# A change to a kernel

A Trainium2 kernel in raw Bass. Each change is traced through the code before it is run; then its result is given, and at the end why.

## The inputs

From the reference program:

~~~python
D_MODEL = 1024
BATCH = 1
SEQ = 512
DEPTH = 2
N_A_LAYERS = DEPTH // 2
N_B_LAYERS = DEPTH - N_A_LAYERS
D_SSM = D_MODEL
SSM_GROUP = 16
N_GROUPS = D_SSM // SSM_GROUP
STATE = 64
N_HEADS = 16
HEAD_DIM = 64
D_ATT = N_HEADS * HEAD_DIM
D_FF = 2816
CONV_W = 3
Q_BLOCK = 128
EPS = 1e-6
DT_MIN = 1e-3
DT_MAX = 1e-1
CTX_LEN = 256
GRID_W = 64
ROPE_BASE = 10000.0
GQA_HEADS = 8
GQA_KV_HEADS = 2
GQA_HEAD_DIM = 64
MLA_HEADS = 8
MLA_Q_RANK = 256
MLA_KV_RANK = 128
MLA_NOPE_DIM = 64
MLA_ROPE_DIM = 32
MLA_V_DIM = 64
ATTN_WIDTH = GQA_HEADS * GQA_HEAD_DIM + MLA_HEADS * MLA_V_DIM
ATTN_SPLITS = (GQA_HEADS * GQA_HEAD_DIM, GQA_KV_HEADS * GQA_HEAD_DIM, GQA_KV_HEADS * GQA_HEAD_DIM,
               MLA_Q_RANK, MLA_KV_RANK, MLA_ROPE_DIM, ATTN_WIDTH)
ATTN_IN = (GQA_HEADS + 2 * GQA_KV_HEADS) * GQA_HEAD_DIM + MLA_Q_RANK + MLA_KV_RANK + MLA_ROPE_DIM + ATTN_WIDTH
HY_WIDTH = D_MODEL
HY_ORDER = 2
HY_SHORT = 3
HY_BANDS = 16
HY_EMB = 1 + 2 * HY_BANDS
HY_FFN = 64
def setup_inputs(seed=0):
    out = dict(first_inputs(seed))
    for name, value in second_inputs(seed + 1).items():
        if name != "x":
            out[name + "_2"] = value
    return out
def setup_inputs(seed=0):
    import zlib
    import numpy as np
    out = dict(_drawn_inputs(seed))
    spreads = {}
    factors = {'norm_mix': 5.403,
     'norm_ffn': 2.794,
     'norm_kv': 5.363,
     'norm_final': 2.871,
     'ssm_a_re': 8.0,
     'ssm_b_re': 3.208,
     'ssm_b_im': 3.172,
     'ssm_c_re': 3.218,
     'ssm_c_im': 3.164,
     'ffn_conv_b': 8.0,
     'ctx_2': 3.129,
     'ada_b_2': 4.483,
     'norm_w_2': 4.952,
     'attn_q_norm_2': 8.0,
     'attn_k_norm_2': 8.0,
     'mla_q_norm_2': 8.0,
     'mla_kv_norm_2': 8.0,
     'hy_conv_b_2': 21.495,
     'hy_ffn_b1_2': 4.393,
     'hy_ffn_b2_2': 3.472,
     'hy_freq_2': 8.0}
    for name, (base, spread) in spreads.items():
        noise = np.random.default_rng([zlib.crc32(name.encode()), seed]).standard_normal(out[name].shape)
        drawn = base * np.exp(spread * noise) if base else spread * noise
        out[name] = __import__('jax').numpy.asarray(drawn.astype(out[name].dtype))
    for name, factor in factors.items():
        out[name] = (out[name] * factor).astype(out[name].dtype)
    return out
~~~

## The kernel

This version passes the check below. Parts that the changes do not touch are left out, as marked.

~~~python
from contextlib import ExitStack
import numpy as np
import concourse.bass as bass
from concourse import mybir
ALU = mybir.AluOpType
ACT = mybir.ActivationFunctionType
AX = mybir.AxisListType
F32 = mybir.dt.float32
F32R = mybir.dt.float32r
P = 128
D = 1024
KT = D // P
L = 512
LC = 256
LA = LC + L
F = 2816
FT = F // P
# ... lines 18 to 24 left out
PANEL = 8 * 256
SLOTS = 4
HALF = KT * P
HALVES = 2 * FT + 3 * KT
BIG = 29760
# ... lines 30 to 46 left out
def build(nc, A, out):
    ctx = ExitStack()
    with ctx:
        def sb(name, w):
            return ctx.enter_context(nc.sbuf_tensor(name, [P, w], F32))
        def sem(name):
            return ctx.enter_context(nc.semaphore(name))
# ... lines 54 to 56 left out
        sq = sb("sq", 4 * L)
        rms = sb("rms", L)
# ... lines 59 to 62 left out
        with nc.sbuf_tensor("Hb", [P, KT * L], F32) as Hb, nc.sbuf_tensor("ring", [P, SLOTS * PANEL], F32) as ring, \
                nc.sbuf_tensor("big", [P, BIG], F32) as big:
            pass
        with nc.sbuf_tensor("h_hi", [P, KT * L], F32R) as h_hi, nc.sbuf_tensor("raw", [P, 4 * HALF], F32) as raw, \
                nc.sbuf_tensor("h_lo", [P, KT * L], F32R) as h_lo, nc.sbuf_tensor("f_hi", [P, FT * L], F32R) as f_hi, \
                nc.sbuf_tensor("f_lo", [P, FT * L], F32R) as f_lo, nc.sbuf_tensor("w_hi", [P, 2 * HALF], F32R) as w_hi, \
                nc.sbuf_tensor("w_lo", [P, 2 * HALF], F32R) as w_lo, \
                nc.sbuf_tensor("ffn_buf", [P, BIG - 2 * FT * L - 4 * HALF], F32) as ffn_buf:
            pass
        with nc.sbuf_tensor("fore", [P, KT * L + SLOTS * PANEL + 26624], F32), \
                nc.sbuf_tensor("tail", [P, BIG - 26624], F32R) as tail:
            pass
        ctx.enter_context(nc.sbuf_tensor("rest", [P, KT * L + SLOTS * PANEL + BIG], F32))
# ... lines 76 to 86 left out
        S = {n: sem(n) for n in (
            "consts_in", "x_in0", "x_in1", "x_in2", "x_in3", "ssm_in", "sq_ready", "sq_used", "h_ready", "x_ready",
            "dve_step", "act_step", "pool_step", "ssm_par_act", "ba_ready", "pw_ready", "hid_one", "d_in", "ada_in0",
            "ada_in1", "w_hi", "w_lo", "w_read", "h_raw", "yt_hi", "h_hi", "h_lo", "gate_hi", "ada_step",
            "ada_sums", "masks_ready", "ca_ready", "bbz_ready", "x_states", "k_diag", "t_zero", "t_in", "t_in_pool",
            "conv_base", "silu_ready", "ln_ready", "sp_raw", "cum_done", "s_lat",
# ... lines 93 to 106 left out
        def take(pe, key, bank=None, n=1, release=None):
            if bank is None:
                bank = turn[0] % 8
                turn[0] += 1
            for r in {last_release[b] for b in range(bank, bank + n)} - {None}:
                pe.wait_ge(*r)
            filled[bank] += 1
            if release is None:
                freed[bank] += 1
                release = (bank_free[bank], freed[bank])
            for b in range(bank, bank + n):
                last_release[b] = release
            assert key not in tile, key
            tile[key] = (bank, filled[bank], release)
            return psum[:, bank:bank + n, :] if n > 1 else psum[:, bank, :]
        def ps(key, n=1):
            b = tile[key][0]
            return psum[:, b:b + n, :] if n > 1 else psum[:, b, :]
        def full(key):
            return bank_full[tile[key][0]], tile[key][1]
        def free(key):
            return tile[key][2]
        def fills(ins, key):
            ins.then_inc(bank_full[tile[key][0]], 1)
        def frees(ins, key):
            ins.then_inc(bank_free[tile[key][0]], 1)
        slots_used, spectra_at = [SLOTS], []
        loads, occupant, loaded, ring_turn = [], [[] for _ in range(SLOTS)], [0] * SLOTS, [0]
        def panel(pe, src, kts, width=256):
            s = ring_turn[0] % slots_used[0]
            ring_turn[0] += 1
            loads.append([src, ring[:, s * PANEL:s * PANEL + kts * width], slot_full[s], occupant[s]])
            loaded[s] += 16
            pe.wait_ge(slot_full[s], loaded[s])
            return s, ring[:, s * PANEL:s * PANEL + kts * width].rearrange("p (k n) -> p k n", k=kts)
        def panel_done(s, after):
            occupant[s] = [after]
# ... lines 144 to 180 left out
        SPLIT_AT = {n: KT * i for i, n in enumerate(("ffn0", "kv", "mix1", "ffn1", "nw1"))}
# ... lines 182 to 191 left out
        def bigv(at, w):
            return big[:, at:at + w]
# ... lines 194 to 212 left out
        PTMP = bigv(P2 + 1024, 256).rearrange("p (r a g) -> p r a g", r=2, a=4)
# ... lines 214 to 217 left out
        HHI, HLO = (h[:, :].rearrange("p (k t) -> p k t", k=KT) for h in (h_hi, h_lo))
        FHI = f_hi[:, :].rearrange("p (k t) -> p k t", k=FT)
        FLO_T = f_lo[:, :].rearrange("p (k t) -> p k t", k=FT)
        LATE_HI, LATE_LO = (f_lo[:, at:at + KT * L].rearrange("p (k t) -> p k t", k=KT) for at in (3072, 3072 + KT * L))
        H_PARTS = {"ffn0": (LATE_HI, LATE_LO), "kv": (LATE_HI, LATE_LO), "mix1": (HHI, HLO), "ffn1": (HHI, HLO),
# ... lines 223 to 236 left out
        ADA_UP = FT - 2
# ... lines 238 to 270 left out
        HA = bigv(0, KT * LA).rearrange("p (k t) -> p k t", k=KT)
        XC = Hb[:, 0:KT * LC].rearrange("p (k t) -> p k t", k=KT)
# ... lines 273 to 283 left out
        VA = bigv(18176, 6 * P).rearrange("p (s n) -> p s n", s=6)
# ... lines 285 to 287 left out
        KA2 = bigv(25088, LA)
        CQ = bigv(25856, 2 * L).rearrange("p (k t) -> p k t", k=2)
        CKV = bigv(26880, LA)
        ROPE = bigv(27648, 4 * L).rearrange("p (a t) -> p a t", a=4)
        KPE = Hb[:, 0:LA]
# ... lines 293 to 329 left out
        def norm_src(name):
            if name == "ctx":
                return [XC[:, k, :] for k in range(KT)], LC, "ones", D
            if name[:2] == "q_":
                return [QA[:, int(name[2]), :]], L, "blk", HD
            if name == "kc":
                return [KA2[:, 0:LC]], LC, "blk", HD
            if name == "kl":
                return [KA2[:, LC:LA]], L, "blk", HD
            if name == "cq":
                return [CQ[:, k, :] for k in range(2)], L, "ones", 2 * P
            if name == "cc":
                return [CKV[:, 0:LC]], LC, "ones", P
            if name == "cl":
                return [CKV[:, LC:LA]], L, "ones", P
            return [X[:, k, :] for k in range(KT)], L, "ones", D
# ... lines 346 to 359 stand in the diff
            if name == "final":
                return rows_of("nw0")
            i, n = WIDE_NORMS.index(name), norm_src(name)[1]
            if name == "ctx":
                return scr[0:n // 4, 3 * L:3 * L + P]
            return rms[0:n // 4, (i % 2) * P:(i % 2 + 1) * P]
        SMALL_NORMS = ("q_0", "q_1", "q_2", "q_3", "kc", "kl", "cq", "cc", "cl")
        @block.tensor
        def _(pe):
            n_sq = [0]
            nh = [0]
            def keep_clock(n, bank=None):
                b = turn[0] % 8 if bank is None else bank
                if n and last_release[b]:
                    pe.wait_ge(*last_release[b])
                for _ in range(n):
                    pe.matmul(psum[:, b, 0:256], mat("ident"), mats[:, 0:256], start=True, stop=True)
            def sums(name, ks):
                o = take(pe, ("norm", name)) if ks[0] == 0 else ps(("norm", name))
                for k in ks:
                    pe.wait_ge(S["sq_ready"], n_sq[0] + 1)
                    n_sq[0] += 1
                    for j in range(4):
                        i = pe.matmul(o[32 * j:32 * j + 32, 0:P], SUM_COLS[:, k, :] if name == "nw0" else mat("ones")[:, 0:32],
                                      sq_of(name, k)[:, j * P:(j + 1) * P], start=k == 0, stop=k == KT - 1,
                                      skip_group_check=True)
                    if name in SPACED and k < KT - 1:
                        i.then_inc(S["sq_used"], 1)
                if ks[-1] == KT - 1:
                    fills(i, ("norm", name))
            def factor(name):
                def mid(t):
                    if t == 0:
                        sums(name, (KT - 1,))
                    if t == 1:
                        if name == "kv":
                            o = take(pe, ("rc", name))
                            pe.wait_ge(S["rn_ready"], WIDE_NORMS.index(name) + 1)
# ... lines 398 to 400 left out
            def norm(name):
                src, n, m, _ = norm_src(name)
                o = take(pe, ("norm", name))
                for k in range(len(src)):
                    pe.wait_ge(S["sq_ready"], n_sq[0] + 1)
                    n_sq[0] += 1
                    if name in WIDE_NORMS:
                        for j in range(n // P):
                            i = pe.matmul(o[32 * j:32 * j + 32, 0:P], mat("ones")[:, 0:32],
                                          sq_of(name, k)[:, j * P:(j + 1) * P], start=k == 0, stop=k == len(src) - 1, skip_group_check=True)
                    else:
                        i = pe.matmul(o[:, 0:n], mat(m), sq[:, (k % 4) * L:(k % 4) * L + n], start=k == 0,
                                      stop=k == len(src) - 1)
# ... lines 414 to 422 stand in the diff
                    at = 32 * j + 16 * (name == "nw0")
                    pick = mat("ident")[0:n // 4, at:at + 1].broadcast_to([n // 4, P])
                    i = pe.matmul(o[:, j * P:(j + 1) * P], pick, rows_of(name), start=True, stop=True)
                fills(i, key)
            def x_release(base, m):
                return None if base is None else (S["x_ready"], base + m + 1)
            def lin(name, w, nb, src, kts=KT, wait=None, n=L, ms=2, x_base=None, beside=None):
                for p_ in range(nb):
                    s, wp = panel(pe, w[p_][:, :], kts)
# ... lines 432 to 443 left out
            def h_wait(k):
                pe.wait_ge(S["h_ready"], nh[0] + k + 1)
            for nb in range(4):
                s, wp = panel(pe, A["ssm_w_in"][nb][:, :], KT)
                for jt in range(2):
                    key = ("u", nb, jt)
                    o = take(pe, key, bank=(2 + 2 * nb + jt) % 4)
                    for jj in range(2):
                        for k in range(KT):
                            if nb == 0 and jt == 0 and jj == 0:
                                h_wait(k)
                            t0 = (2 * jt + jj) * P
# ... lines 456 to 489 left out
            for t in range(8):
# ... lines 491 to 497 left out
                for r in range(2):
                    for g_ in range(4):
                        for gh in range(2):
                            c0 = (r * 4 + g_) * 64
# ... lines 502 to 547 left out
            def lin_split(key_of, w, tiles, hi_wait, lo_wait, beside=None, x_base=None, h=(HHI, HLO), mid=None):
# ... lines 549 to 568 left out
            def h_hi_wait(name):
                return lambda k: pe.wait_ge(S["h_hi"], SPLIT_AT[name] + k + 1)
            def h_lo_wait(name):
                return lambda k: pe.wait_ge(S["h_lo"], SPLIT_AT[name] + k + 1)
            enter_halves([full(("Y", 7))])
            lin_split(lambda t: ("glu", t), A["ssm_w_glu"], 16, lambda k: pe.wait_ge(S["yt_hi"], k + 1),
# ... lines 575 to 582 left out
            def ffn(l):
                sums(f"ffn{l}", range(KT - 1))
                def beside(t):
                    if t % 2 and 1 <= t // 2 <= ADA_UP:
                        ada_turn(ADA_UP1 * l + t // 2 - 1)
                lin_split(lambda t: (f"up{l}", t), A[f"ffn_w_up{l}"], 2 * FT, h_hi_wait(f"ffn{l}"), h_lo_wait(f"ffn{l}"), beside,
                          h=H_PARTS[f"ffn{l}"], mid=factor(f"ffn{l}"))
                for m in range(KT):
                    key = (f"down{l}", m)
                    o = take(pe, key, release=x_release(8 + 16 * l, m))
                    for kc in range(3):
# ... lines 594 to 605 left out
                        else:
                            fills(i, key)
                            half_read.append(full(key))
                    for j in ADA_DOWN[m - 1] if l == 0 and m else ():
                        ada_turn(j)
                    if m == 4:
# ... lines 612 to 620 stand in the diff
            lin_split(lambda t: ("k", t), A["kv_k"], 8, h_hi_wait("kv"), h_lo_wait("kv"), h=H_PARTS["kv"],
                      mid=factor("kv"), beside=lambda t: ada_turn(ADA_UP + 7) if t == 1 else None)
            for c in range(2):
                tiles = [take(pe, ("v", c, t)) for t in range(4)]
                for q in range(4):
                    hi, lo = half_panel(pe, A["kv_v"][4 * c + q][:, :], KT)
# ... lines 627 to 640 left out
            lin_split(lambda t: ("q", t), A["attn_w_q"], 8, h_hi_wait("mix1"), h_lo_wait("mix1"),
# ... lines 642 to 670 left out
            def cumulate(h):
# ... lines 672 to 683 left out
                for ready, sp in ((S["sp_hi"], SPH), (S["sp_lo"], SPL)):
                    pe.wait_ge(ready, 2 * h + 1)
# ... lines 686 to 696 left out
            def values(t, late):
                if t == 0 and not late:
                    for c in range(2):
                        for t_ in range(4):
                            pe.wait_ge(*free(("v", c, t_)))
# ... lines 702 to 721 left out
                    cumulate(h - 1)
            def o_wait(k):
                pe.wait_ge(*free(("o", k)))
            lin_split(lambda t: ("wo", t), A["attn_w_o"], 8, o_wait, o_wait, x_base=16, h=(LATE_HI, LATE_LO))
# ... lines 726 to 774 stand in the diff
            slots_used[0] = 2
            pe.wait_ge(S["qkv_ready"], len(SMALL_NORMS) + 1)
            for t in (4, 0, 1, 2, 3):
                key = ("rot", t)
                o = take(pe, key, bank=t)
                fills(pe.matmul(o, mat("rope"), QA[:, t, :] if t < 4 else KA2[:, LC:LA], start=True, stop=True), key)
            s, wp = panel(pe, A["mla_w_uq"][0][:, :], 2, width=1024)
# ... lines 782 to 792 left out
            s, wp = panel(pe, A["mla_w_ukv"][0][:, :], 1, width=1024)
# ... lines 794 to 803 left out
            def sm_scores(n):
# ... lines 805 to 813 left out
                if n == 32:
                    pe.wait_ge(S["q_pe_in"], 128)
                    for t in range(4):
                        pe.wait_ge(*free(("qm", t)))
                        for seg in range(2):
                            pe.wait_ge(*free(("km", t, seg)))
# ... lines 820 to 839 left out
            def sm_values(p_):
# ... lines 841 to 845 left out
                if p_ == 0:
                    pe.wait_ge(*free(("va", 1)))
# ... lines 848 to 873 left out
            def hidden(m):
                if m not in HID_BESIDE:
                    return
                i_ = HID_BESIDE.index(m)
                o = take(pe, ("hid", i_))
# ... lines 879 to 895 stand in the diff
            pe.wait_ge(S["first_ready"], 3)
            def filter_norm(u):
                key = ("nrm", u)
                o = take(pe, key)
# ... lines 900 to 902 left out
                fills(i, key)
# ... lines 904 to 952 left out
            def z_back(o_, hf):
                keys = [("y", o_, 4 * hf + c) for c in range(4)]
# ... lines 955 to 981 left out
                    z_back(*BACK_AT[t])
            enter_halves([full(("f", 1, 1, 3))])
            spectra_at.append(len(loads) + 4)
# ... lines 985 to 996 stand in the diff
                sp.dma_start(dst, src).then_inc(S[s], 16)
            put(SM[:, 0:3, :], A["ssm_a"][:, :, :], "ssm_in")
            put(cols[:, :], A["cols"][:, :], "cols_in")
            for i in range(2):
                put(X[:, 2 * i:2 * i + 2, :], A["x"][:, 2 * i:2 * i + 2, :], f"x_in{i}")
            for n, (src, dst, landed, after) in enumerate(loads):
# ... lines 1003 to 1014 left out
                sp.dma_start(dst, src).then_inc(landed, 16)
# ... lines 1016 to 1020 left out
        def _(act):
# ... lines 1022 to 1027 left out
            n_used, n_x = [0], [0]
            def norm(name, ready=None, then=None, mid=None):
                src, n, _, d = norm_src(name)
                if name in WIDE_NORMS:
                    act.preload_act_table_set("sqrt_and_others")
                if name in WIDE_NORMS[2:]:
                    act.wait_ge(*full(("rb", WIDE_NORMS[WIDE_NORMS.index(name) - 2])))
                for k, s in enumerate(src):
                    if ready:
                        ready(k)
                    if k >= 4:
                        act.wait_ge(S["sq_used"], n_used[0] + k - 3)
                    act.activation(sq[:, (k % 4) * L:(k % 4) * L + n], s, ACT.Square).then_inc(S["sq_ready"], 1)
                n_used[0] += len(src) - 1
                if then is not None:
                    split_hi(then)
                if mid is not None:
                    split_hi(mid)
                act.wait_ge(*full(("norm", name)))
                if name in WIDE_NORMS:
                    dst = rows_of(name)
                    o = ps(("norm", name))[0:n // 4, 0:P]
                else:
                    dst, o = rms[:, 0:n], ps(("norm", name))[:, 0:n]
                frees(act.activation(dst, o, ACT.Sqrt, bias=eps[0:o.shape[0], :], scale=1.0 / d), ("norm", name))
                if then is not None:
                    split_hi(then + 1)
            eps = small[:, 639:640]
            def x_wait(k):
                act.wait_ge(S["x_ready"], n_x[0] + k + 1)
            def evac(key, dst, src=None, func=ACT.Copy, **kw):
                act.wait_ge(*full(key))
                frees(act.activation(dst, ps(key) if src is None else src, func, **kw), key)
            def split_hi(n):
                act.wait_ge(raw_full[n % 4], 16 * (n // 4 + 1))
                for w in half_gate.get(n, []):
                    act.wait_ge(*w)
                if n >= 2:
                    act.wait_ge(*half_read[n - 2])
                w = half_width[n]
                act.activation(w_parts(n)[0], raw[:, (n % 4) * HALF:(n % 4) * HALF + w], ACT.Copy).then_inc(S["w_hi"], 1)
            def split_rows(name, ks):
                for k in ks:
                    act.wait_ge(S["h_raw"], k + 1)
                    act.activation(HHI[:, k, :], split_buf(name, k), ACT.Copy).then_inc(S["h_hi"], 1)
            def gained(name, k):
# ... lines 1074 to 1080 stand in the diff
                act.activation(sq_of(name, k), X[:, k, :], ACT.Square).then_inc(S["sq_ready"], 1)
# ... lines 1082 to 1089 stand in the diff
                n_x[0] += 8
                n_used[0] += 7 * (name in SPACED)
            def context_squares():
                act.wait_ge(S["ctx_in"], 16)
                for k in range(KT):
                    act.activation(sq_of("ctx", k), XC[:, k, :], ACT.Square).then_inc(S["sq_ready"], 1)
            def context_root():
                act.wait_ge(*full(("norm", "ctx")))
                frees(act.activation(rows_of("ctx"), ps(("norm", "ctx"))[0:LC // 4, 0:P], ACT.Sqrt,
                                     bias=eps[0:LC // 4, :], scale=1.0 / D), ("norm", "ctx"))
            act.wait_ge(S["ssm_in"], 16)
            act.activation(SM[:, 3, :], SM[:, 2, :], ACT.Exp).then_inc(S["ssm_par_act"], 1)
            def square_mix0(k):
                act.wait_ge(S[f"x_in{k // 2}"], 16)
                act.activation(sq_of("mix0", k).rearrange("p (t m) -> p m t", t=4),
                               X[:, k, :].rearrange("p (m t) -> p m t", t=4), ACT.Square).then_inc(S["sq_ready"], 1)
# ... lines 1106 to 1115 left out
            act.wait_ge(*full(("norm", "mix0")))
            frees(act.activation(rows_of("mix0"), ps(("norm", "mix0"))[:, 0:P], ACT.Sqrt, bias=eps, scale=1.0 / D),
                  ("norm", "mix0"))
            act.wait_ge(S["cols_in"], 16)
            act.activation(small[:, 616:632], cols[:, COLS["c"]:COLS["c"] + 16], ACT.Silu).then_inc(S["s_lat"], 1)
            for nb in range(4):
                for jt in range(2):
                    key = ("u", nb, jt)
                    act.wait_ge(*full(key))
                    if nb == 0 and jt == 0:
                        act.wait_ge(*free(("rb", "mix0")))
                    for jj in range(2):
                        v = ps(key)[:, jj * 256:jj * 256 + 256].rearrange("p (g h) -> p g h", g=16)
                        i = act.activation(UTM[:, 16 * nb:16 * nb + 16, 2 * jt + jj, :], v, ACT.Copy,
                                           scale=R4[:, 2 * jt + jj:2 * jt + jj + 1])
# ... lines 1131 to 1177 left out
            def ffn(l):
# ... lines 1179 to 1190 left out
                for m in range(FT):
# ... lines 1192 to 1194 left out
                    act.activation(CONVG[:, m % 2, :], ZR[:, m % 2, :], ACT.Identity,
                                   bias=col(f"conv{l}", 3 * FT + m), scale=col(f"conv{l}", 2 * FT + m)) \
# ... lines 1197 to 1201 left out
                    if m < FT - 1:
                        split_hi(n0 + 2 * m + 4)
                        split_hi(n0 + 2 * m + 5)
                gate_hi(FT - 2)
                silu(FT - 1)
                gate_hi(FT - 1)
                if l:
                    act.preload_act_table_set("sqrt_and_others")
                for n in range(n0 + 2 * FT + 2, n0 + HALVES):
# ... lines 1211 to 1221 stand in the diff
                for h in (2 * t, 2 * t + 1):
                    act.activation(KS[half(h), h, :], KQ[t % 2][half(h), :], ACT.Copy).then_inc(S["ks_hi"], 1)
            split_hi(HALVES_AT["k"])
            row("kv", 7)
            split_hi(HALVES_AT["k"] + 1)
            root("kv")
            for t in range(8):
                split_hi(HALVES_AT["k"] + t + 2)
# ... lines 1230 to 1240 left out
            def softplus(h):
# ... lines 1242 to 1251 left out
                for q, (lo, hi) in enumerate(SP_PARTS):
                    if h >= 1:
                        weights(h - 1, q)
                    act.activation(LN_[b][:, lo:hi], LN_[b][:, lo:hi], ACT.Ln, bias=1.0).then_inc(S["ln_ready"], 1)
# ... lines 1256 to 1273 left out
            row("ffn1", 6)
            split_hi(HALVES_AT["ffn1"] + 1)
            row("ffn1", 7)
            ffn(1)
            row("nw0", 7)
            root("nw0")
            for k in range(KT):
# ... lines 1281 to 1286 stand in the diff
                    act.activation(LAT_HI[k], HA[:, k, LC:LA], ACT.Copy).then_inc(S["lat_hi"], 1)
            lat_parts(range(4))
            for t in range(4):
                evac(("qa", t), QA[:, t, :])
                if t < 2:
                    lat_parts((2 * t + 4, 2 * t + 5))
# ... lines 1293 to 1323 stand in the diff
            def two_heads(key, first, second, n):
                act.wait_ge(*full(key))
                step(act.activation(first, ps(key)[0:64, 0:n], ACT.Copy))
                own()
                frees(act.activation(second, ps(key)[64:128, 0:n], ACT.Copy), key)
# ... lines 1329 to 1342 left out
            def sm_evac(n):
                if n >= 4:
                    act.wait_ge(*values_read(n - 4))
                for c in range(1 + (n % 2 == 0)):
                    evac(("pt", n, c), PT[n % 4][:, 3 * c:3 * c + 3, :],
                         src=ps(("pt", n, c))[:, 0:384].rearrange("p (s n) -> p s n", s=3))
# ... lines 1349 to 1355 left out
            for n in range(64 + 2):
# ... lines 1357 to 1362 left out
                if n in (45, 47):
                    split_hi(HALVES_AT["wo2"] + (n - 45) // 2)
            gated_hi(7)
            def hidden(i):
                act.wait_ge(S["arg_ready"], 2 + i)
                act.activation(HID[i][0:64, :], ARG[0:64, :], ACT.Sin).then_inc(S["hid_ready"], 1)
            for t in range(6):
# ... lines 1370 to 1382 stand in the diff
                    evac(("fs", u, f, a), scr[:, (a // 2) * 512:(a // 2) * 512 + 512])
            n0 = HALVES_AT["hy"]
            for u in range(4):
                if u == 3:
                    split_hi(n0)
                    split_hi(n0 + 1)
# ... lines 1389 to 1418 left out
            def z_hi(k):
                act.wait_ge(S["gate2"], k + 1)
                act.activation(H_PARTS["wo3"][0][k], Z0[:, k, :], ACT.Copy).then_inc(S["z_hi"], 1)
            for n in range(32):
                w, t = n // 8, n % 8
                split_hi(n0 + n + 2)
                if w < 3:
                    act.wait_ge(*full((f"z{w}", t)))
                    act.activation((Z0, Z1, Z2)[w][:, t, :], ps((f"z{w}", t)), ACT.Identity,
                                   bias=col("hyb", 8 * w + t), scale=col("hyw", 24 + 8 * w + t)) \
                        .then_inc(S["conv_base"], 1)
                else:
# ... lines 1431 to 1436 left out
                    evac(("zg", t), SILU_G[t % 2], func=ACT.Silu)
                if n in TURN_AT:
                    z_turn(*TURN_AT[n])
                if n in SPECTRUM_AT:
                    z_odd(SPECTRUM_AT[n])
                if n - 1 in TURN_AT:
                    z_skip(*TURN_AT[n - 1])
# ... lines 1444 to 1454 stand in the diff
            def step(i):
                i.then_inc(S["pool_step"], 1)
                steps[0] += 1
# ... lines 1458 to 1474 left out
            for hf in range(2):
                pool.dma_start(scr[16 * hf:16 * hf + 16, 0:GH], A["ssm_d"][:, hf * GH:(hf + 1) * GH]).then_inc(S["d_in"], 16)
# ... lines 1477 to 1515 left out
            def other_half(sig, h, dst, src):
                pool.dma_start(dst[half(h + 1), :], src[half(h), :]).then_inc(S[sig], 16)
# ... lines 1518 to 1553 left out
            for n in range(HALVES):
# ... lines 1555 to 1557 left out
                if n == 2 * FT + 5:
                    pool.wait_ge(*full(("up1", 2 * FT - 1)))
                    pool.dma_start(XC[:, :, :], A["ctx"][:, :, :]).then_inc(S["ctx_in"], 16)
            pool.wait_ge(S["x_ready"], 32)
            pool.wait_ge(*full(("norm", "nw0")))
            pool.dma_start(ROPE[:, :, :], A["rope"][:, :, :]).then_inc(S["rope_in"], 16)
            for n in range(HALVES_AT["lat"], HALVES_AT["wo2"]):
                split_lo(n)
            for a in range(2):
                own_, other = slice(64 * a, 64 * a + 64), slice(64 - 64 * a, 128 - 64 * a)
                for part, ready in ((KH, 2 * a + 1), (KL, 2 * a + 2)):
                    pool.wait_ge(S["k_split"], ready)
# ... lines 1570 to 1576 left out
            pool.wait_ge(*free(("kpe", 0)))
            pool.wait_ge(*free(("kpe", 1)))
            for h in range(8):
                pool.tensor_copy(KM[64:96, h, :], KPE[64:96, :]).then_inc(S["km_ready"], 1)
# ... lines 1581 to 1584 left out
            pool.dma_start(small[0:64, 0:128], A["hy_w12"][:, :]).then_inc(S["hid_in"], 16)
            pool.dma_start(EMB[0:33, :], A["emb"][:, :]).then_inc(S["hid_in"], 16)
# ... lines 1587 to 1591 left out
            pool.dma_start(W3[0:65, :], A["hy_w3"][:, :]).then_inc(S["w3_in"], 16)
            pool.dma_start(DEC[:, :, :], A["decay"][:, :, :]).then_inc(S["dec_in"], 16)
            for t in range(6):
                split_lo(HALVES_AT["wo2"] + t + 2)
            for t in range(8):
                pool.wait_ge(*full(("wo2", t)))
            pool.dma_start(DFT[:, :], A["dft"][:, :]).then_inc(S["dft_in"], 16)
# ... lines 1599 to 1617 left out
        def _(dve):
# ... lines 1619 to 1625 left out
            def inv_rms(name):
                _, n, _, _ = norm_src(name)
                dve.wait_ge(*free(("norm", name)))
                if name in WIDE_NORMS:
                    dve.reciprocal(rows_of(name), rows_of(name)).then_inc(S["rn_ready"], 1)
                    dve.wait_ge(*full(("rb", name)))
                    return ps(("rb", name))[:, 0:n]
# ... lines 1633 to 1636 left out
                frees(dve.tensor_copy(rms[:, 0:L], ps(("rb", name))), ("rb", name))
            def norm(name, gain, dst, shift=None, sig="h_ready"):
                src, n, _, _ = norm_src(name)
                r = inv_rms(name)
                for k, s in enumerate(src):
                    if shift is None:
                        STT(dst(k), s, gain(k), r, ALU.mult, ALU.mult).then_inc(S[sig], 1)
                    else:
                        step(STT(dst(k), s, gain(k), r, ALU.mult, ALU.mult))
                        if k:
                            dve.wait_ge(S["dve_step"], steps[0] - 1)
                            TS(dst(k - 1), dst(k - 1), shift(k - 1), None, ALU.add).then_inc(S[sig], 1)
                if shift is not None:
                    own()
                    TS(dst(k), dst(k), shift(k), None, ALU.add).then_inc(S[sig], 1)
# ... lines 1652 to 1681 left out
            for k in range(KT):
                dve.wait_ge(S[f"x_in{k // 2}"], 16)
                TS(H[:, k, :].rearrange("p (t m) -> p t m", t=4), X[:, k, :].rearrange("p (m t) -> p t m", t=4),
                   col("mix0", k), None, ALU.mult).then_inc(S["h_ready"], 1)
# ... lines 1686 to 1693 left out
            t1, t2 = PTMP[:, 0, :, :], PTMP[:, 1, :, :]
# ... lines 1695 to 1736 left out
            dve.wait_ge(*free(("norm", "mix0")))
            dve.reciprocal(rows_of("mix0"), rows_of("mix0")).then_inc(S["rn_ready"], 1)
# ... lines 1739 to 1745 left out
            dve.wait_ge(*full(("rb", "mix0")))
            frees(dve.tensor_copy(R4, ps(("rb", "mix0"))[:, 0:P:32]), ("rb", "mix0"))
# ... lines 1748 to 1787 left out
            def rest(name, k):
                hi, lo = H_PARTS[name]
                dve.wait_ge(S["h_hi"], SPLIT_AT[name] + k + 1)
# ... lines 1791 to 1891 left out
            def factor(name):
# ... lines 1893 to 1896 left out
                dve.wait_ge(*free(("rb", name)))
            def ffn(l):
# ... lines 1899 to 1931 left out
                def beside(m):
                    for j in ADA_DOWN[m - 2] if m > 1 else () if m else (ADA_UP - 2, ADA_UP - 1):
                        ada_reduce(j)
                    for j in ADA_DOWN[m]:
                        ada_sum(j)
                def finish(m):
                    if m == 0:
# ... lines 1939 to 1948 stand in the diff
                                     ALU.mult))
                            own()
                            TS(XC[:, k, :], XC[:, k, :], adac(0, 0, k, 1), None, ALU.add).then_inc(S["ctx_ready"], 1)
                add_x(f"down{l}", beside=finish if l else beside, factor=8 + 16 * l, then=None if l else "kv")
# ... lines 1953 to 2022 left out
            dve.wait_ge(*free(("norm", "nw0")))
            dve.reciprocal(rows_of("nw0"), rows_of("nw0")).then_inc(S["rn_ready"], 1)
            dve.wait_ge(*full(("rb", "nw0")))
            for k in range(KT):
                STT(HA[:, k, LC:LA], X[:, k, :], adac(0, 1, k), ps(("rb", "nw0")), ALU.mult, ALU.mult) \
                    .then_inc(S["lat_scaled"], 1)
            dve.wait_ge(*full(("rb", "final")))
# ... lines 2030 to 2032 left out
            for k in range(KT):
                dve.wait_ge(S["lat_hi"], k + 1)
                TT(LAT_LO[k], HA[:, k, LC:LA], LAT_HI[k].bitcast(F32), ALU.subtract).then_inc(S["lat_lo"], 1)
# ... lines 2036 to 2042 left out
            dve.wait_ge(S["qkv_ready"], len(SMALL_NORMS) + 1)
# ... lines 2044 to 2071 left out
            def rope_key():
                k_, turned = KPE[64:96, LC:LA], scr[64:96, 0:L]
                dve.wait_ge(*free(("kpe", 1)))
# ... lines 2075 to 2109 left out
            def gated_lo(t):
                dve.wait_ge(S["g_hi"], t + 1)
                dve.wait_ge(*full(("s", 31)))
                TT(HLO[:, t, :], G2[:, t, :], HHI[:, t, :].bitcast(F32), ALU.subtract).then_inc(S["g_lo"], 1)
# ... lines 2114 to 2145 left out
            def hidden(m):
                if m - 1 in HID_BESIDE:
                    hidden_arg(HID_BESIDE.index(m - 1))
                if m in (4, 6):
                    dve.wait_ge(S["w3_in"], 16)
                    for u in (m - 4, m - 3):
                        f, b, a = FORTH[u][0:65, :], BACKW[u][0:65, :], APART[u][0:65, :]
                        TT(a, f, b, ALU.subtract).then_inc(S["w3_mixed"], 1)
                        dve.wait_ge(S["w3_mixed"], 2 * u + 1)
                        TT(f, f, b, ALU.add).then_inc(S["w3_mixed"], 1)
                if m == 7:
                    dve.memset(EMB[0:65, 0:2 * P], 0.0).then_inc(S["first_ready"], 1)
                    dve.wait_ge(S["first_ready"], 1)
                    dve.wait_ge(S["hid_ready"], 2)
                    dve.wait_ge(S["hid_one"], 1)
                    for i, sign in enumerate((-1.0, 1.0)):
                        TS(FIRST[i][0:65, 0:1], HID[1][0:65, 0:1], sign, None, ALU.mult).then_inc(S["first_ready"], 1)
            dve.wait_ge(S["x_normed"], 8)
            add_x("wo2", lambda m: adac(0, 2, m), beside=hidden)
            dve.wait_ge(*free(("norm", "nw1")))
            dve.reciprocal(rows_of("nw1"), rows_of("nw1")).then_inc(S["rn_ready"], 1)
# ... lines 2167 to 2195 left out
            dve.wait_ge(*full(("rb", "nw1")))
            keep_r("nw1")
            dve.wait_ge(*free(("rb", "nw1")))
# ... lines 2199 to 2283 left out
            def z_rest(k):
                dve.wait_ge(S["z_hi"], k + 1)
                TT(H_PARTS["wo3"][1][k], Z0[:, k, :], H_PARTS["wo3"][0][k].bitcast(F32), ALU.subtract) \
                    .then_inc(S["z_lo"], 1)
# ... lines 2288 to 2317 left out
def _panels(w, width=256):
# ... lines 2319 to 2386 left out
    def paired(w, width=256):
# ... lines 2388 to 2450 left out
~~~

## The check

Each version is built for the chip and then run in the instruction-level simulator with its race detector on. The run must end, and the outputs must be finite and agree with the reference within bounds. A version can fail by a data race, a semaphore race, a deadlock, NaN or inf, wrong values, a read of memory that it has not written, or a refusal by the build. The simulator fills memory that was never written with NaN and refuses most reads of bytes that still belong to an earlier tile.

## Change 1, to the kernel above

~~~diff
--- before.py
+++ after.py
@@ -346,14 +346,12 @@
         R_RELEASE = {"final": ("x_normed", 8), "nw0": ("lat_scaled", 8), "ctx": ("ctx_ready", 8),
                      "final2": ("out_done", 8)}
         WIDE_NORMS = ("mix0", "ffn0", "kv", "ffn1", "ctx", "nw0", "nw1", "final2")
-        SPACED = ("kv", "nw0", "nw1", "final2")
+        SPACED = ("kv", "nw0")
         def sq_of(name, k):
             if name in ("mix0", "ffn0", "ffn1"):
                 return bigv(P1 + k * L, L)
             if name == "ctx":
                 return Hb[:, 2048 + k * LC:2048 + (k + 1) * LC]
-            if name == "nw1":
-                return bigv(22528 + (k % 4) * L, L)
             return sq[:, (k % 4) * L:(k % 4 + 1) * L]
         SUM_COLS = ffn_buf[:, 0:32 * KT].rearrange("p (k n) -> p k n", k=KT)
         def rows_of(name):
@@ -414,9 +412,11 @@
                     if k < len(src) - 1 and name != "ctx":
                         i.then_inc(S["sq_used"], 1)
                 fills(i, ("norm", name))
+                if name in WIDE_NORMS and name not in ("mix0", "ctx", "nw1"):
+                    spread(name)
             def spread(name):
                 key, r, n = ("rb", name), R_RELEASE.get(name), norm_src(name)[1]
-                keep_clock(6 if name in ("nw0", "final2") else 0)
+                keep_clock(3 if name == "final2" else 0)
                 o = take(pe, key, release=r and (S[r[0]], r[1]))
                 pe.wait_ge(S["rn_ready"], WIDE_NORMS.index("nw0" if name == "final" else name) + 1)
                 for j in range(n // P):
@@ -612,9 +612,9 @@
                         sums("nw0" if l else "kv", range(4))
                     if m >= 5 and l:
                         sums("nw0", (m - 1,))
-                    if m == 2 and l:
+                    if m == 3 and l:
                         norm("ctx")
-                    if m == 3 and l:
+                    if m == 5 and l:
                         spread("ctx")
             ffn(0)
             sums("kv", range(4, KT - 1))
@@ -726,49 +726,46 @@
             ffn(1)
             leave_halves(full(("up1", 2 * FT - 1)))
             slots_used[0] = SLOTS
-            keep_clock(10)
+            ring_turn[0] = 2
+            kv_s, kvp = panel(pe, A["in_kv"][0][:, :], KT)
+            ckv_s, ckvp = panel(pe, A["in_ckv"][0][:, :], KT, width=192)
+            lat = lambda k: HA[:, k, LC:LA]
+            ctx_k = lambda k: XC[:, k, :]
+            def keys(what, seg, src, n):
+                wp, c0, c1, r0 = {"ka": (kvp, 0, P, 0), "ckv": (ckvp, 0, P, 0), "kpe": (ckvp, P, 192, 64)}[what]
+                o = take(pe, (what, seg))
+                for k in range(KT):
+                    i = pe.matmul(o[r0:r0 + c1 - c0, 0:n], wp[:, k, c0:c1], src(k), start=k == 0, stop=k == KT - 1)
+                fills(i, (what, seg))
+            def token_values(seg, src, n):
+                o = take(pe, ("va", seg))
+                for t_ in range(n // P):
+                    for k in range(KT):
+                        i = pe.matmul(o[:, t_ * P:(t_ + 1) * P], src(k)[:, t_ * P:(t_ + 1) * P], kvp[:, k, P:2 * P],
+                                      start=k == 0, stop=k == KT - 1)
+                fills(i, ("va", seg))
+            pe.wait_ge(S["ctx_ready"], 8)
+            keys("ka", 0, ctx_k, LC)
             sums("nw0", (KT - 1,))
+            keys("ckv", 0, ctx_k, LC)
             spread("nw0")
-            lat = lambda k: HA[:, k, LC:LA]
+            token_values(0, ctx_k, LC)
             lin("qa", A["in_q"], 2, lat, wait=h_wait, beside=lambda m: spread("final") if m == 1 else None)
             enter_halves([full(("down1", 7))])
-            pe.wait_ge(S["ctx_ready"], 8)
             nh[0] += 8
-            def tokens(k, a, b):
-                return XC[:, k, a:b] if b <= LC else HA[:, k, a:b]
-            s, wp = panel(pe, A["in_kv"][0][:, :], KT)
-            for seg, (a, b) in enumerate(((0, LC), (LC, LA))):
-                key = ("ka", seg)
-                o = take(pe, key)
-                for k in range(KT):
-                    i = pe.matmul(o[:, 0:b - a], wp[:, k, 0:P], tokens(k, a, b), start=k == 0, stop=k == KT - 1)
-                fills(i, key)
-            for t2 in range(2):
-                key = ("va", t2)
-                o = take(pe, key)
-                for t_ in range(3):
-                    for k in range(KT):
-                        t0 = (3 * t2 + t_) * P
-                        i = pe.matmul(o[:, t_ * P:(t_ + 1) * P], tokens(k, t0, t0 + P), wp[:, k, P:2 * P],
-                                      start=k == 0, stop=k == KT - 1)
-                fills(i, key)
-                norm(SMALL_NORMS[t2])
-            panel_done(s, full(key))
+            keys("ka", 1, lat, L)
+            norm(SMALL_NORMS[0])
+            token_values(1, lat, L)
+            norm(SMALL_NORMS[1])
+            panel_done(kv_s, full(("va", 1)))
             lat_hi, lat_lo = (lambda k: pe.wait_ge(S["lat_hi"], k + 1)), (lambda k: pe.wait_ge(S["lat_lo"], k + 1))
             lin_split(lambda t: ("cq", t), A["in_cq"], 2, lat_hi, lat_lo, beside=lambda m: norm(SMALL_NORMS[2]) if m else None,
                       h=(LAT_HI, LAT_LO))
-            s, wp = panel(pe, A["in_ckv"][0][:, :], KT, width=192)
-            for seg, (a, b) in enumerate(((0, LC), (LC, LA))):
-                for what, c0, c1, r0 in (("ckv", 0, P, 0), ("kpe", P, 192, 64)):
-                    key = (what, seg)
-                    o = take(pe, key)
-                    for k in range(KT):
-                        i = pe.matmul(o[r0:r0 + c1 - c0, 0:b - a], wp[:, k, c0:c1], tokens(k, a, b), start=k == 0,
-                                      stop=k == KT - 1)
-                    fills(i, key)
-                if seg == 0:
-                    norm(SMALL_NORMS[3])
-            panel_done(s, full(key))
+            keys("kpe", 0, ctx_k, LC)
+            keys("ckv", 1, lat, L)
+            norm(SMALL_NORMS[3])
+            keys("kpe", 1, lat, L)
+            panel_done(ckv_s, full(("kpe", 1)))
             lin_split(lambda t: ("gate", t), A["in_gate"], 8, lat_hi, lat_lo,
                       beside=lambda m: norm(SMALL_NORMS[4 + m]) if m < 5 else None, h=(LAT_HI, LAT_LO))
             leave_halves(full(("gate", 7)))
@@ -879,17 +876,11 @@
                 pe.wait_ge(*((S["hid_ready"], 1) if i_ else (S["hid_in"], 32)))
                 w, h = (small[0:64, 64:128], HID[0][0:64, :]) if i_ else (small[0:33, 0:64], EMB[0:33, :])
                 fills(pe.matmul(o[0:64, :], w, h, start=True, stop=True), ("hid", i_))
-            def beside_wo2(m):
-                hidden(m)
-                if m >= 5:
-                    sums("nw1", range(4) if m == 5 else (m - 2,))
             enter_halves([full(("s", 39))])
             lin_split(lambda t: ("wo2", t), A["attn_w_out"], 8, lambda k: pe.wait_ge(S["g_hi"], k + 1),
-                      lambda k: pe.wait_ge(S["g_lo"], k + 1), beside=beside_wo2, x_base=32, h=H_PARTS["wo2"])
+                      lambda k: pe.wait_ge(S["g_lo"], k + 1), beside=hidden, x_base=32, h=H_PARTS["wo2"])
             leave_halves(full(("wo2", 7)))
-            sums("nw1", (KT - 2,))
-            keep_clock(10)
-            sums("nw1", (KT - 1,))
+            norm("nw1")
             pe.wait_ge(S["hid_ready"], 2)
             pe.wait_ge(S["hid_one"], 1)
             pe.wait_ge(S["w3_mixed"], 8)
@@ -985,12 +976,8 @@
             lin_split(lambda t: (f"z{t // 8}" if t < 24 else "zg", t % 8), A["hy_in"], 32, h_hi_wait("nw1"), h_lo_wait("nw1"),
                       beside=convolve)
             lin_split(lambda t: ("wo3", t), A["hy_w_out"], 8, lambda k: pe.wait_ge(S["z_hi"], k + 1),
-                      lambda k: pe.wait_ge(S["z_lo"], k + 1), x_base=40, h=H_PARTS["wo3"],
-                      beside=lambda m: sums("final2", range(4) if m == 5 else (m - 2,)) if m >= 5 else None)
-            sums("final2", (KT - 2,))
-            keep_clock(10)
-            sums("final2", (KT - 1,))
-            spread("final2")
+                      lambda k: pe.wait_ge(S["z_lo"], k + 1), x_base=40, h=H_PARTS["wo3"])
+            norm("final2")
         @block.sync
         def _(sp):
             def put(dst, src, s):
@@ -1074,7 +1061,7 @@
                 act.activation(H_PARTS[name][0][:, k, :], X[:, k, :], ACT.Copy, scale=col(name, k)).then_inc(S["h_hi"], 1)
             def row(name, k):
                 x_wait(k)
-                if name in SPLIT_AT and name != "nw1":
+                if name != "nw0":
                     gained(name, k)
                 if name in SPACED and k >= 4:
                     act.wait_ge(S["sq_used"], n_used[0] + k - 3)
@@ -1082,8 +1069,6 @@
             def root(name):
                 if name != "nw0":
                     act.preload_act_table_set("sqrt_and_others")
-                if name in ("nw1", "final2"):
-                    act.wait_ge(*full(("rb", WIDE_NORMS[WIDE_NORMS.index(name) - 2])))
                 act.wait_ge(*full(("norm", name)))
                 frees(act.activation(rows_of(name), ps(("norm", name))[:, 0:P], ACT.Sqrt,
                                      bias=col("eps") if name == "nw0" else eps, scale=1.0 / D), ("norm", name))
@@ -1211,11 +1196,16 @@
                     split_hi(n)
                     m = (n - n0 - 2 * FT) // 3
                     if (n - n0 - 2 * FT) % 3 == 2 and m:
-                        if l and m == 1:
+                        if l == 0:
+                            row("kv", m - 1)
+                        elif m == 3:
                             context_squares()
-                        row("nw0" if l else "kv", m - 1)
-                        if l and m == 3:
-                            context_root()
+                            for k in range(3):
+                                row("nw0", k)
+                        elif m > 3:
+                            if m == 5:
+                                context_root()
+                            row("nw0", m - 1)
             ffn(0)
             def key_parts(t):
                 act.wait_ge(*free(("k", t)))
@@ -1281,6 +1271,9 @@
                 act.wait_ge(S["lat_scaled"], k + 1)
                 act.activation(HA[:, k, LC:LA], HA[:, k, LC:LA], ACT.Identity, bias=ada[:, 2 * k:2 * k + 1]) \
                     .then_inc(S["h_ready"], 1)
+            evac(("ka", 0), KA2[:, 0:LC], src=ps(("ka", 0))[:, 0:LC])
+            evac(("ckv", 0), CKV[:, 0:LC], src=ps(("ckv", 0))[:, 0:LC])
+            evac(("va", 0), VA[:, 0:2, :].rearrange("p s n -> p (s n)"), src=ps(("va", 0))[:, 0:LC])
             def lat_parts(ks):
                 for k in ks:
                     act.wait_ge(S["h_ready"], 8 + k + 1)
@@ -1293,31 +1286,46 @@
             n_lat = HALVES_AT["lat"]
             split_hi(n_lat)
             split_hi(n_lat + 1)
-            evac(("ka", 0), KA2[:, 0:LC], src=ps(("ka", 0))[:, 0:LC])
-            evac(("ka", 1), KA2[:, LC:LA])
-            def small_norm(i, mid=None):
+            def small_squares(i):
                 name = SMALL_NORMS[i]
-                if i:
-                    act.wait_ge(S["qkv_ready"], i + (i > 6))
+                src, n, _, _ = norm_src(name)
                 src0 = {"q_": ("qa", 3), "kc": ("ka", 0), "kl": ("ka", 1), "cq": ("cq", 1), "cc": ("ckv", 0),
                         "cl": ("ckv", 1)}[name if name[:2] != "q_" else "q_"]
                 act.wait_ge(*free(src0))
-                norm(name, mid=mid)
-            for t2 in range(2):
-                evac(("va", t2), VA[:, 3 * t2:3 * t2 + 3, :].rearrange("p s n -> p (s n)"), src=ps(("va", t2))[:, 0:384])
-                small_norm(t2)
+                for k, s in enumerate(src):
+                    act.activation(sq[:, k * L:k * L + n], s, ACT.Square).then_inc(S["sq_ready"], 1)
+                n_used[0] += len(src) - 1
+            def small_root(i):
+                name = SMALL_NORMS[i]
+                _, n, _, d = norm_src(name)
+                if i:
+                    act.wait_ge(S["qkv_ready"], i + (i > 6))
+                act.wait_ge(*full(("norm", name)))
+                frees(act.activation(rms[:, 0:n], ps(("norm", name))[:, 0:n], ACT.Sqrt, bias=eps, scale=1.0 / d),
+                      ("norm", name))
+            small_squares(0)
+            evac(("ka", 1), KA2[:, LC:LA])
+            small_root(0)
+            small_squares(1)
+            evac(("va", 1), VA[:, 2:6, :].rearrange("p s n -> p (s n)"))
+            small_root(1)
+            small_squares(2)
             for t in range(2):
                 split_hi(n_lat + 2 + t)
                 evac(("cq", t), CQ[:, t, :])
-            small_norm(2)
-            for seg, (a, b) in enumerate(((0, LC), (LC, LA))):
-                evac(("ckv", seg), CKV[:, a:b], src=ps(("ckv", seg))[:, 0:b - a])
-                evac(("kpe", seg), KPE[64:128, a:b], src=ps(("kpe", seg))[64:128, 0:b - a])
-                if seg == 0:
-                    small_norm(3)
+            small_root(2)
+            small_squares(3)
+            evac(("kpe", 0), KPE[64:128, 0:LC], src=ps(("kpe", 0))[64:128, 0:LC])
+            evac(("ckv", 1), CKV[:, LC:LA])
+            small_root(3)
+            small_squares(4)
+            evac(("kpe", 1), KPE[64:128, LC:LA], src=ps(("kpe", 1))[64:128, :])
             for i in range(8):
                 if i < 5:
-                    small_norm(4 + i, mid=n_lat + 4 + i)
+                    split_hi(n_lat + 4 + i)
+                    small_root(4 + i)
+                    if i < 4:
+                        small_squares(5 + i)
                 elif i == 5:
                     split_hi(n_lat + 9)
                 evac(("gate", i), G2[:, i, :], func=ACT.Silu)
@@ -1370,13 +1378,10 @@
                 split_hi(HALVES_AT["wo2"] + t + 2)
                 if t == 3:
                     hidden(0)
-                if t:
-                    row("nw1", t - 1)
             hidden(1)
             act.wait_ge(S["hid_ready"], 2)
-            for k in range(5, KT):
-                row("nw1", k)
-            root("nw1")
+            norm("nw1", ready=x_wait)
+            n_x[0] += 8
             def spectrum_odd(u, f):
                 act.wait_ge(S["spec_used"], 2 * u + f)
                 for a in (1, 3):
@@ -1444,11 +1449,7 @@
             z_hi(7)
             for t in range(6):
                 split_hi(HALVES_AT["wo3"] + t + 2)
-                if t:
-                    row("final2", t - 1)
-            for k in range(5, KT):
-                row("final2", k)
-            root("final2")
+            norm("final2", ready=x_wait)
         @block.gpsimd
         def _(pool):
             steps = [0]
@@ -1939,10 +1940,10 @@
                         ada_reduce(46)
                         ada_reduce(47)
                         ada_finish()
-                    if m == 3:
+                    if m == 5:
                         dve.wait_ge(*free(("norm", "ctx")))
                         dve.reciprocal(rows_of("ctx"), rows_of("ctx")).then_inc(S["rn_ready"], 1)
-                    if m == 4:
+                    if m == 6:
                         dve.wait_ge(*full(("rb", "ctx")))
                         for k in range(KT):
                             step(STT(XC[:, k, :], XC[:, k, :], adac(0, 1, k, 1), ps(("rb", "ctx"))[:, 0:LC], ALU.mult,
~~~

### Trace

1. Hunks in order.
- `SPACED` shrinks to kv and nw0; nw1 squares move from `bigv(22528...)` to `sq`.
- PE `norm` gains `spread(name)` for some wide norms; `keep_clock` in `spread` changes.
- `norm("ctx")` moves from m=2 to m=3, and `spread("ctx")` from m=3 to m=5.
- `ring_turn[0] = 2`. The kv and ckv panels load before qa, and the first context projections run before nw0 finishes. Value tiles become 2+4 tokens.
- nw1 and final2 go back to `norm` on PE and ACT.
- ACT `row`/`root` conditions change, and the context squares and root move.
- Context evacuations come early; small norms split into squares and root.
- DVE `finish` thresholds go 3/4 to 5/6.

2. Does the new `spread` in `norm` duplicate a key? The printed `norm` calls are ctx, nw1, final2 and the small norms. Only final2 is wide and not excluded, and its explicit `spread("final2")` is removed. One spread remains, so the assert in `take` holds.

3. Do `sq_used` counts agree? Up to nw1, PE increments mix0 7, kv 7, nw0 7, cq 1 = 22. ACT adds 7 for mix0, 7 in `root("kv")`, 7 in `root("nw0")` and 1 in `small_squares(6)` = 22. For nw1, square k=4 waits for 23, which is PE's first read, and k=7 waits for 26. PE adds 7, giving 29, and ACT adds 7. final2 starts at 29 on both. Each slot k%4 is rewritten only after its reader finished.

4. Does the order of `sq_ready` match across ACT and PE in ffn(1)? ACT at m=3: eight ctx squares, then nw0 rows 0, 1, 2; m=4: row 3; m=5: `context_root`, row 4; m=6: row 5; m=7: row 6; later row 7. PE: ctx after down 3, `sums` 0..3 at m=4, then 4, 5, 6 at m=5, 6, 7, and 7 after `keys("ka", 0)`. The orders are the same.

5. Can the later context norm lock up? At m=5 ACT's last split waits on `half_read[n - 2]`, the first third of down 5, which PE can issue. Next `context_root` needs the ctx sums, issued at m=3. DVE `finish(5)` waits on that root and raises `rn_ready` to 5. PE first does `sums("nw0", (4,))`, which needs x 4 and row 4, neither depending on the spread; then `spread("ctx")` waits `rn_ready` 5. DVE `finish(6)` waits for rb ctx, filled before down 6, and raises `ctx_ready` to 8. PE's new wait on it comes after all down tiles. No cycle appears.

6. Banks, counting takes from down 0 = t0: d1 t1, d2 t2, d3 t3, norm ctx t4, d4 t5, norm nw0 t6, d5 t7, rb ctx t8 (d0's bank), d6 t9, d7 t10, ka0 t11 (d3), ckv0 t12 (norm ctx), rb nw0 t13 (d4), va0 t14 (norm nw0). The last waits for ACT's root, whose sums were issued before. Then qa0 t15 (d5), qa1 t16 (rb ctx, `ctx_ready` 8), rb final t17, qa2 t18, qa3 t19, in ka0's bank. ACT evacuates ka0 after its `h_ready` loop and before waiting on qa0, so qa3 proceeds. ka1 t20 takes ckv0's bank and va1 t22 takes va0's, both freed in that group.

7. Ring slots: `h_hi` covers Hb, `raw` (4096 columns) covers ring slots 0 and 1, and `h_lo` covers 2 and 3. kv gets slot 2, ckv slot 3, then qa 4%4=0 and 5%4=1. Could kv overwrite live `h_lo`? `leave_halves(full(("up1", 2 * FT - 1)))` names the last reader of `h_lo`, though its body is left out. The streamed halves of cq and gate use raw, so keeping kv and ckv in 2 and 3 is consistent. Later `slots_used` is 2 and 0%2=0, 1%2=1. Slots stay clear of `HLO`.

8. Are early evacuation targets still live? KA2 is big 25088..25856, within `w_lo` (24576..26624). CKV 26880..27648 starts just past `SUM_COLS` (26624..26880). VA 18176..18944 is in `f_lo`. Each evacuation waits for a PE tile issued after down 7, and the Trainium skill's TensorE page says matmuls complete in program order, so the PE readers are finished. The other ffn_buf tenants are partly unseen, but the ROPE load already claims the neighbouring area after nw0's sums.

9. XC versus KPE: KPE is Hb columns 0..768, over XC. The last XC reader is `keys("kpe", 0)`, and the first KPE write is `evac(("kpe", 0))`, waiting for that tile. ka0, ckv0 and va0 precede it on PE. The order closes this overlap.

10. Shapes: `va` 0 is 2×128=256 into `VA[:, 0:2]`; `va` 1 is 4×128=512 into `VA[:, 2:6]`, one full bank. kpe: `wp[:, k, 128:192]` into `o[64:128]`, M=64 at column start 64. Each 128-column value group finishes before the next start. The PSUM page says the start clears written bits for the bank but not data, so finished groups survive.

11. Small norms: ACT `small_squares(i+1)` follows `small_root(i)`, which waited for `full(("norm", ...))`, so `sq` is no longer read. `rms` is rewritten only after `qkv_ready` reaches i + (i > 6), because cq contributes two. Sources: squares(4) needs ka0, (5) ka1, (6) cq1, (7) ckv0, (8) ckv1, all evacuated earlier on ACT. PE order q_0, va1, q_1, cq/q_2, kpe0, ckv1, q_3, kpe1 meets ACT's: ka1, root 0, squares 1, va1, root 1, squares 2, cq, root 2, squares 3, kpe0, ckv1, root 3, squares 4, kpe1. No inversion.

12. Gate loop: at i=0 `split_hi(n_lat+4)` waits for gate 0's half, which PE reads after halves already split. PE then does norm 4, whose square is already issued. gate 4 needs gate 0's bank, freed in i=0. At i=4 only `small_root(8)` remains. It advances.

13. nw1 in `sq`: does something live there? The printed wait `hid_ready` 2 stands before the first square, so both Sin reads of ARG have finished. Where the hidden-filter buffers lie is in left-out lines; nothing printed puts them in `sq`. `rms` slot 0 is protected by the wait on rb ctx, and final2's slot 1 by the wait on rb nw0. `n_x` grows by 8 after nw1, as `root` did.

14. Removed `keep_clock` calls only repeated matmuls into the next bank, and the next `take` waits for the same release. For final2, three such matmuls go to the bank `take` then claims, after its release. `row` with `name != "nw0"` still covers ffn0, kv and ffn1 for `gained`.

15. No fault was followed to a failure. The riskiest new accesses are the kv panel in slot 2, closed by the up1 wait given to `leave_halves`, and nw1's squares in `sq`, guarded by `hid_ready` 2. Left-out placements leave some doubt. The forecast is a pass.

Verdict before the run: it passes the check (chance of passing: 82 in 100).

### Result

The version passed the check. It also gave the right result on a Trainium2 chip.

## Why change 1 passed

A near version deadlocked:

~~~text
DeadlockException: Deadlock detected!
simulate(): machine quiescent with 70 timeline(s) still parked — deadlock:
  core 0 I-11378: parked on SemWait { wait: SyncWait { sync_type: semaphore, id: 100, ant_name: Some("bank_full0"), wait_mode: sem_ge_imm, wait_value: Some(46), wait_reg: None }, receive_overhead_ns: 0 }
  core 0 I-13065: parked on SemWait { wait: SyncWait { sync_type: semaphore, id: 107, ant_name: Some("bank_full7"), wait_mode: sem_ge_imm, wait_value: Some(37), wait_reg: None }, receive_overhead_ns: 8 }
[cut]
~~~

From that version to this one:

~~~diff
--- before.py
+++ after.py
@@ -730,5 +730,4 @@
             kv_s, kvp = panel(pe, A["in_kv"][0][:, :], KT)
             ckv_s, ckvp = panel(pe, A["in_ckv"][0][:, :], KT, width=192)
-            nh[0] += 8
             lat = lambda k: HA[:, k, LC:LA]
             ctx_k = lambda k: XC[:, k, :]
~~~

The easiest place to break was the count behind `h_wait` in the rewritten latent projections. It waits for `h_ready` at `nh[0] + k + 1`. DVE raises `h_ready` to 8 for mix0, and the ACT loop that finishes `HA[:, k, LC:LA]` raises it to 16. ACT's own `lat_parts` waits for `8 + k + 1`, so `lin("qa", ..., wait=h_wait)` needs `nh[0]` to be 8 and waits for 9 to 16. The first advance of `nh[0]` is in left-out lines. The passing version adds 8 only after that `lin`.

The near version differs by one more `nh[0] += 8` before it. Its qa waits therefore ask for 17 to 24. No printed line supplies those before qa, and the 8 increments of this phase stop at 16. PE stops, qa is never filled, and ACT cannot pass `evac(("qa", t), ...)`. The two printed timelines wait on `bank_full0` at 46 and `bank_full7` at 37, which only PE's fills raise. They are likely consumers starved behind the stopped PE; the message names neither tile, and PE's own wait is not in the lines shown.

The deciding rule comes from the code: the target of a wait on a rising semaphore must cover the increment that signals the needed data, and must be reachable by increments that do not themselves depend on that wait. The context tiles need no part of this count, because they wait on `ctx_ready` at 8.

The trace in hindsight. The forecast was right, but no step examined the decisive count: `nh[0]` against `h_ready` is missing. Steps 5, 6 and 12 cover banks and the ctx chain, and they recount correctly.

Step 13 is false in "`rms` slot 0 is protected by the wait on rb ctx": ctx rows are in `scr`, so the tile which that wait names does not read slot 0. Its claim for final2's slot 1 is also too strong: the wait on rb nw0 does not cover later uses, and the small norms and `rms[:, 0:L]` copies use that slot afterwards. The slot's later users include the small norms and `rms[:, 0:L]` copies, some of them left out.

Steps 7, 8 and 13 rested partly on left-out lines: the body of `leave_halves`, the other tenants of `ffn_buf`, and the hidden-filter placements. The run showed no simulator failure from these, and the chip's result was right.

To carry over. When a projection phase is reordered, recompute every Python-side counter added to a semaphore target, here `nh[0]` in `h_wait`, at each call against the increments actually issued by then, as well as the banks and buffers.
